# A change to a kernel

A Trainium2 kernel in Tile. Each change is traced through the code before it is run; then its result is given, and at the end why.

## The inputs

From the reference program:

~~~python
D_MODEL = 1024
BATCH = 1
SEQ = 512
DEPTH = 2
N_EVEN = (DEPTH + 1) // 2
N_ODD = DEPTH // 2
NORM_EPS = 1e-6
RG_WIDTH = D_MODEL
RG_HEADS = 8
RG_HEAD_DIM = RG_WIDTH // RG_HEADS
RG_CONV = 4
RG_C = 8.0
RG_CONV_LEFT = 2
SC_WIDTH = D_MODEL
SC_CONV = 3
SC_CONV_LEFT = 1
EVEN_IN = 2 * RG_WIDTH + 4 * SC_WIDTH
EVEN_MIX = RG_WIDTH + SC_WIDTH
GLA_HEADS = 4
GLA_KEY = D_MODEL // 2
GLA_VAL = D_MODEL
GLA_DK = GLA_KEY // GLA_HEADS
GLA_DV = GLA_VAL // GLA_HEADS
GLA_RANK = 16
GLA_NORMALIZER = 16.0
GLA_CHUNK = 64
ODD_IN = 2 * GLA_KEY + 2 * GLA_VAL + 2 * GLA_RANK
N_A_LAYERS = DEPTH // 2
N_B_LAYERS = DEPTH - N_A_LAYERS
HEAD_DIM = 64
SB_HEADS = D_MODEL // HEAD_DIM
NSA_HEADS = D_MODEL // HEAD_DIM
NSA_KV_HEADS = 4
NSA_GROUP = NSA_HEADS // NSA_KV_HEADS
N_BRANCHES = 3
ROPE_DIMS = HEAD_DIM // 4
ROPE_THETA = 500000.0
D_FF = -(-8 * D_MODEL // (3 * 256)) * 256
Q_BLOCK = 128
SEL_Q_BLOCK = 64
CMP_BLOCK = 32
CMP_STRIDE = 16
CMP_HIDDEN = 4 * HEAD_DIM
SEL_BLOCK = 64
def setup_inputs(seed=0):
    out = dict(first_inputs(seed))
    for name, value in second_inputs(seed + 1).items():
        if name != "x":
            out[name + "_2"] = value
    return out
def setup_inputs(seed=0):
    import zlib
    import numpy as np
    out = dict(_drawn_inputs(seed))
    spreads = {}
    factors = {'rg_gate_b': 8.0,
     'ffn1_norm_2': 8.0,
     'mix_norm_2': 6.218,
     'ffn2_norm_2': 8.0,
     'kv_norm_2': 8.0,
     'nsa_k_norm_2': 8.0,
     'cmp_pos_k_2': 8.0,
     'cmp_pos_v_2': 36.208,
     'nsa_q_norm_2': 8.0}
    for name, (base, spread) in spreads.items():
        noise = np.random.default_rng([zlib.crc32(name.encode()), seed]).standard_normal(out[name].shape)
        drawn = base * np.exp(spread * noise) if base else spread * noise
        out[name] = __import__('jax').numpy.asarray(drawn.astype(out[name].dtype))
    for name, factor in factors.items():
        out[name] = (out[name] * factor).astype(out[name].dtype)
    return out
~~~

## The kernel

This version passes the check below. Parts that the changes do not touch are left out, as marked.

~~~python
from contextlib import ExitStack, nullcontext
import numpy as np
import concourse.bass as bass
import concourse.tile as tile
from concourse import mybir
F32 = mybir.dt.float32
F32R = mybir.dt.float32r
AF = mybir.ActivationFunctionType
OP = mybir.AluOpType
AX = mybir.AxisListType
PSUM = bass.MemoryType.PSUM
T = 512
# ... lines 13 to 49 left out
class Kernel:
    def __init__(self, tc, A, start=None, stop=None):
        self.tc, self.nc, self.A, self.start, self.stop = tc, tc.nc, A, start, stop
    def tmp(self, w=512, dt=F32, name="tmp"):
        return self.tp.tile([128, w], dt, tag="tmp" if dt == F32 else "tmpr", name=name)
    def wload(self, src, n=2048, eng=None, high=True):
        nc = self.nc
        ws = self.sb.tile([128, n], F32, tag="ws", name="ws")
        wh = self.sb.tile([128, n], F32R, tag="wh", name="wh")
        wl = self.sb.tile([128, n], F32R, tag="wl", name="wl")
        with self.tc.high_priority() if high else nullcontext():
            nc.sync.dma_start(ws, src)
            for a in range(0, n, 1024):
                b = min(a + 1024, n)
                nc.scalar.activation(wh[:, a:b], ws[:, a:b], AF.Copy)
                (eng or nc.vector).tensor_tensor(wl[:, a:b], ws[:, a:b], wh[:, a:b].bitcast(F32), OP.subtract)
        return wh, wl
# ... lines 67 to 71 left out
    def hilo(self, src, hi, lo):
        self.nc.scalar.activation(hi, src, AF.Copy)
        self.nc.vector.tensor_tensor(lo, src, hi.bitcast(F32), OP.subtract)
    def hilo_new(self, src):
        t = [self.tmp(dt=F32R) for _ in range(2)]
        self.hilo(src, *t)
        return t
    def proj(self, w, x, width=256, nk=8, ms=None, mid=None):
        wh, wl = w
# ... lines 81 to 90 left out
        wh, wl = w
# ... lines 92 to 99 left out
    def sq_acc(self, N, src, m, s=FULL):
        nc = self.nc
        if m == 0:
            if s.start in (None, 0):
                N["acc"] = self.sb.tile([128, T], F32, tag="acc", name="acc")
            nc.scalar.activation(N["acc"][:, s], src, AF.Square)
        else:
            q = self.sb.tile([128, T], F32, tag="sq", name="sq")
            nc.scalar.activation(q[:, s], src, AF.Square)
# ... lines 109 to 119 left out
    def root(self, ps, y, t):
# ... lines 121 to 123 left out
        nc.scalar.activation(t, y, AF.Square)
        nc.vector.scalar_tensor_tensor(t, ps, 1024 * EPS, t, op0=OP.add, op1=OP.mult)
        nc.scalar.activation(y, y, AF.Copy, scale=-1.0 / 2048)
# ... lines 127 to 132 left out
        nc.vector.tensor_scalar(t, t, -0.5, 1.5, op0=OP.mult, op1=OP.add)
    def r_tok(self, R):
        nc = self.nc
        ps = self.pss.tile([128, 4, 128], F32, tag="ss", name="rt")
        for j in range(4):
            nc.tensor.transpose(ps[:, j, :], R[:, 128 * j:128 * j + 128], self.ident)
        r = self.cc["rtok"]
        nc.vector.tensor_copy(r, ps[:, :, 0])
        return r
    def xg_new(self):
        return (self.sb.tile([128, 8, T], F32R, tag="xh", name="xh"),
                self.sb.tile([128, 8, T], F32R, tag="xl", name="xl"))
    def xg(self, xg, m, g, s=FULL):
        nc = self.nc
        gc = self.prm[:, COL[g] + m:COL[g] + m + 1]
        nc.scalar.activation(xg[0][:, m, s], self.h[m][:, s], AF.Copy, scale=gc)
        nc.vector.scalar_tensor_tensor(xg[1][:, m, s], self.h[m][:, s], gc, xg[0][:, m, s].bitcast(F32),
                                       op0=OP.mult, op1=OP.subtract)
    def finish(self, m, g, s=FULL):
        if g is None:
            self.nc.sync.dma_start(self.A["out"][:, m, s], self.h[m][:, s])
            return
        if m == 0 and s.start in (None, 0):
            self.xn, self.N = self.xg_new(), {}
        self.xg(self.xn, m, g, s)
        self.sq_acc(self.N, self.h[m][:, s], m, s)
    def post(self, R, x, tag, g, nxt, s, ms=range(8)):
        nc = self.nc
        R, hp = R[:, :256], R[:, 256:]
        for m in ms:
            gc = self.prm[:, COL[g] + m:COL[g] + m + 1]
            t = self.tp.tile([128, 256], F32, tag=tag, name="xs")
            nc.sync.dma_start(t, x[:, m, s])
            h = self.h[m][:, s]
            pool = m % 2 == 0 and s == HALVES[0]
            y = h if pool else hp
            nc.vector.scalar_tensor_tensor(y, h, gc, R, op0=OP.mult, op1=OP.mult)
            (nc.gpsimd if pool else nc.vector).tensor_tensor(h, t, y, OP.add)
            self.finish(m, nxt, s)
    def out_post(self, lhs, Y, x, tags, g, nxt, ptags):
        nc = self.nc
        A, B = HALVES
        Rp = self.pj.tile([128, T], F32, tag=ptags[2], name="Rp")
        sums = [self.pj.tile([128, T], F32, tag=t, name="ss")[:, A] for t in (ptags[0], ptags[1])]
        roots = [self.sb.tile([128, T], F32, tag=t, name="root") for t in ("R", "acc")]
        sq = {}
        def out(m, s):
            ps = self.pj.tile([128, T], F32, tag="pj", name="y")
# ... lines 181 to 190 stand in the diff
            nc.tensor.matmul(sums[i], self.ones, sq.pop(m), start=start, stop=stop)
        def factor(i, R):
            y, t = (roots[i][:, s] for s in HALVES)
            nc.vector.scalar_tensor_tensor(R[:, A], t, -3072.0, y, op0=OP.add, op1=OP.mult)
            return R
        for m in range(8):
            out(m, A)
            if m in (3, 5, 7):
                total(0, m - 2, m == 3)
        a6, a7 = sq[6], sq[7]
        out(0, B)
        nc.tensor.matmul(sums[0], self.ones, a6, start=False, stop=False)
        out(1, B)
        nc.tensor.matmul(sums[0], self.ones, a7, start=False, stop=True)
        self.root(sums[0], roots[0][:, A], roots[0][:, B])
        R = factor(0, Rp)
        for m in range(2, 8):
            out(m, B)
            total(1, m - 2, m == 2)
            self.post(R, x, tags[1], g, nxt, A, range(max(m - 3, 0), m - 2) if m < 7 else range(4, 8))
        with self.tc.high_priority():
            total(1, 6)
            total(1, 7, stop=True)
            self.root(sums[1], roots[1][:, A], roots[1][:, B])
        def tail(tag, ptag):
            with self.tc.high_priority():
                R = factor(1, self.pj.tile([128, T], F32, tag=ptag, name="Rp"))
            self.post(R, x, tag, g, nxt, B)
        self.halves = tail
    def out_part(self, m, w, Y, first):
        wh, wl = w
        ps = self.pj.tile([128, T], F32, tag="pj", name="y")
        for k in range(4):
            c = slice(k * 512 + m % 4 * 128, k * 512 + m % 4 * 128 + 128)
            self.mm3(ps, (wh[:, c], wl[:, c]), Y[k], k == 0, k == 3)
        if first:
            self.nc.scalar.activation(self.h[m], ps, AF.Copy)
        else:
            self.nc.vector.tensor_tensor(self.h[m], ps, self.h[m], OP.add)
    def begin(self, ws, x, tag="pj", xs=None, extra=None):
        tags = [tag] * len(ws) if isinstance(tag, str) else tag
        out = [[self.pj.tile([128, T], F32, tag=t, name="pj") for _ in range(2)] for t in tags]
        ws = list(ws)
        halves = bool(self.halves)
        def product(n, k, s):
            wh, wl = ws[n]
            for m in range(2):
# ... lines 238 to 240 left out
        for n in range(len(ws)):
            for k in range(8):
# ... lines 243 to 247 left out
                if k == 4 and n + 1 < len(ws) and callable(ws[n + 1]):
                    ws[n + 1] = ws[n + 1]()
# ... lines 250 to 252 left out
        if halves:
            for k in range(8):
                for n in range(len(ws)):
# ... lines 256 to 262 left out
    def run(self):
        tc, nc, A = self.tc, self.nc, self.A
        with ExitStack() as stack:
            sb0 = stack.enter_context(tc.tile_pool(name="sb", bufs=1))
            self.dr = stack.enter_context(tc.tile_pool(name="dr", bufs=1, space=bass.MemoryType.DRAM))
            self.stack_ = stack
            self.sb = Bufs(sb0, {"ws": 2, "wh": 2, "wl": 2, "sq": 1, "acc": 2, "R": 1,
# ... lines 270 to 273 left out
            with tc.high_priority():
                ws, wh, wl = (self.sb.tile([128, 2048], dt, tag=t, name=t) for t, dt in (("ws", F32), ("wh", F32R), ("wl", F32R)))
                for m in range(8):
                    if m % 2 == 0:
                        nc.sync.dma_start(ws[:, 256 * m:256 * m + 512], A["ev_in"][0][:, 256 * m:256 * m + 512])
# ... lines 279 to 294 left out
            def first(m):
                s = slice(256 * m, 256 * m + 512)
                nc.scalar.activation(wh[:, s], ws[:, s], AF.Copy)
                nc.vector.tensor_tensor(wl[:, s], ws[:, s], wh[:, s].bitcast(F32), OP.subtract)
                for n in (m, m + 1):
                    self.finish(n, parts[a][2])
            self.w0 = wh, wl, first
# ... lines 302 to 311 left out
    def even(self):
        tc, nc, A, prm = self.tc, self.nc, self.A, self.prm
        POOL = (1, 5)
        self.log_exp()
        wh, wl, parts = self.w0
# ... lines 317 to 321 left out
        with tc.tile_pool(name="ev", bufs=1, reuse_waits="tile") as p0, tc.tile_pool(name="evp", bufs=1, space=PSUM, reuse_waits="tile") as pp:
            p = self.tp = Bufs(p0, {"tmp": 2, "tmpr": 2, "yh": 6, "yl": 6, "pad": 2, "sz": 3, "et": 12, "t4": 1, "th": 2,
# ... lines 324 to 370 left out
            def recurrence(i):
                G = groups[i]
                gh, gl = (p.tile([128, 1024], F32R, tag=t, name=t) for t in ("gh", "gl"))
                ws = self.sb.tile([128, 2048], F32, tag="ws", name="gs")[:, :1024]
                nc.sync.dma_start(ws, A["ev_gate"][i])
                nc.scalar.activation(gh, ws, AF.Copy)
                (nc.gpsimd if i else nc.vector).tensor_tensor(gl, ws, gh.bitcast(F32), OP.subtract)
                t4 = p.tile([128, 4, T], F32, tag="t4", name="t4")
                todo = []
                def second(m, d, t, th, a):
                    nc.vector.scalar_tensor_tensor(th, a, 1.0, th, op0=OP.add, op1=OP.mult)
                    nc.vector.tensor_scalar(a, th, -1.0, 1.0, op0=OP.mult, op1=OP.add)
                    nc.vector.scalar_tensor_tensor(t4[:, 2 * m + d, :], th, 2.0, th, op0=OP.subtract, op1=OP.mult)
# ... lines 384 to 418 left out
                for m in range(2):
# ... lines 420 to 422 left out
                    self.hilo(h, *G["Y"][m])
                    yield
            def first(i, m, ps):
# ... lines 426 to 431 left out
                self.hilo(ua, *ur)
# ... lines 433 to 444 left out
            def dense(i):
                G = groups[i]
                def products(n, w=None, ready=()):
                    w = w or self.wload(A["ev_in"][6 * i + n], eng=nc.gpsimd if n in POOL else None)
                    for m in range(2):
                        yield m, (ready[m] if m < len(ready) else self.proj(w, x, ms=[m])[0])
                def out(n):
                    w = self.wload(A["ev_out"][i - 1, n], eng=nc.gpsimd)
                    for m in range(4):
                        self.out_part(4 * n + m, w, groups[i - 1]["Y"], i == 1)
                        if m % 2:
                            yield
                if i:
                    for m, ps in products(0):
                        first(i, m, ps)
                        yield
                    w, ready = None, ()
                else:
                    pa = start()
                    w = self.wload(A["ev_in"][1], high=False)
                    ready = self.proj(w, x, ms=[0], mid=lambda: self.rstd(N))
                    for m in range(2):
                        first(i, m, pa[m])
                        if m == 0:
                            constants()
                        yield
                for m, ps in products(1, w, ready):
                    G["sz"].append(silu2(ps))
                    yield
                bs, vs = [], []
                for m, ps in products(2):
                    xb = et()
                    scaled(ps, xb)
                    bs.append(xb)
                    yield
                if i:
                    yield from out(0)
                for m, ps in products(3):
                    pad = padded(1, 3)
                    nc.vector.tensor_tensor(bs[m], bs[m], N["R"], OP.mult)
                    nc.vector.tensor_tensor(pad[:, 1:1 + T], ps, bs[m], OP.mult)
                    v = bs[m]
                    conv(pad, 3, "sc_w", 2 * i + m, None, v)
                    vs.append(v)
                    yield
                if i in (1, 2):
                    yield from out(1)
                for m, ps in products(4):
                    nc.vector.tensor_tensor(vs[m], vs[m], N["R"], OP.mult)
                    nc.vector.tensor_tensor(vs[m], ps, vs[m], OP.mult)
                    yield
                for m, ps in products(5):
                    sz = silu2(ps)
                    nc.vector.scalar_tensor_tensor(vs[m], vs[m], 0.5, sz, op0=OP.mult, op1=OP.mult)
                    G["Y"][2 + m] = [p.tile([128, T], F32R, tag=t, name=t) for t in (("yh", "yl") if i < 3 else ("uar", "uar"))]
                    self.hilo(vs[m], *G["Y"][2 + m])
                    yield
                if i == 3:
                    yield from out(1)
            groups = [{"ua": [], "ur": [], "sz": [], "Y": [None] * 4} for _ in range(4)]
# ... lines 505 to 511 stand in the diff
                            if next(r, 1):
                                steps.remove(r)
            for r in steps:
                for _ in r:
                    pass
            ws = self.sb.tile([128, 2048], F32, tag="ws", name="ws")
            nc.sync.dma_start(ws, A["ev_out"][3, 0])
            oh = p.tile([128, 4, T], F32R, tag="t4", name="oh").rearrange("p a b -> p (a b)")
            nc.scalar.activation(oh, ws, AF.Copy)
            W = []
            for k, t in enumerate(("gh", "gl")):
                c = slice(1024 * k, 1024 * k + 1024)
                ol = p.tile([128, 1024], F32R, tag=t, name="ol")
                nc.gpsimd.tensor_tensor(ol, ws[:, c], oh[:, c].bitcast(F32), OP.subtract)
                W.append((oh[:, c], ol))
            wh, wl = self.wload(A["ev_out"][3, 1])
            W += [(wh[:, :1024], wl[:, :1024]), (wh[:, 1024:], wl[:, 1024:])]
            self.w0 = self.wload(A["od_qk"][0])
            self.log_exp()
            self.out_post(lambda k, m: [t[:, 128 * m:128 * m + 128] for t in W[k]], groups[3]["Y"], A["x"], ("et", "et"), "even_post", "odd_pre", ("ss", "g", "g"))
    def odd(self):
        tc, nc, A, prm = self.tc, self.nc, self.A, self.prm
        x, N = self.xn, self.N
        with tc.tile_pool(name="od", bufs=1, reuse_waits="tile") as p0, \
                tc.tile_pool(name="odp", bufs=1, space=PSUM, reuse_waits="tile") as pp:
            p = self.tp = Bufs(p0, {"tmp": 6, "tmpr": 8, "gq": 4, "oh": 4, "ol": 4, "vh": 6, "vl": 6, "gr": 1, "qk": 4,
                                    "S": 3, "Sh": 8, "o": 2, "sm": 8})
            ps_ = self.pj = self.pss = Bufs(pp, {"pj": 2, "z": 1, "c": 3, "o": 2}, {"ss": "c"})
# ... lines 540 to 549 stand in the diff
                nc.vector.tensor_tensor(lr[:32], ps[:32], N["R"][:32], OP.mult)
                for g in (0, 64):
                    nc.scalar.activation(lrs[g:g + 32], lr[:32], AF.Copy)
                    nc.vector.tensor_tensor(lrs[g + 32:g + 64], lr[:32], lrs[:32].bitcast(F32), OP.subtract)
            def decay(h, d):
                ps = ps_.tile([128, T], F32, tag="z", name="z")
                nc.tensor.matmul(ps, wg[:, 512 * d + 128 * h:512 * d + 128 * h + 128], lrs, start=True, stop=True)
                b = prm[:, COL["b_gate"] + 4 * d + h:COL["b_gate"] + 4 * d + h + 1]
                u, z = self.tmp(), self.tmp()
                nc.scalar.activation(u, ps, AF.Abs, bias=b)
                nc.scalar.activation(u, u, AF.Exp, scale=-1.0)
                nc.scalar.activation(u, u, AF.Ln, bias=self.cc["one"][:, :1])
                nc.scalar.activation(z, ps, AF.Identity, bias=b)
                nc.vector.scalar_tensor_tensor(u, z, 0.0, u, op0=OP.min, op1=OP.subtract)
                o = slice(None) if d == 0 else slice(None, None, -1)
                nc.vector.tensor_tensor_scan(z[:, o], cg["reset"], u[:, o], 0.0, op0=OP.mult, op1=OP.add)
                mid, end = (63, 127) if d == 0 else (64, 0)
                sm = p.tile([128, 16], F32, tag="sm", name="sm")
                zb = blocks(z)
                nc.vector.tensor_tensor(blocks(u), zb, zb[:, :, mid:mid + 1].to_broadcast([128, 4, 128]), OP.subtract)
                nc.scalar.activation(sm[:, 0:4], zb[:, :, mid], AF.Exp, scale=1.0 / 16)
                nc.scalar.activation(z, u, AF.Exp, scale=1.0 / 16)
                nc.scalar.activation(u, u, AF.Exp, scale=-1.0 / 16)
                a, n = (0, 1) if d == 0 else (1, 0)
                nc.vector.tensor_tensor(sm[:, 4 + a:7 + a], zb[:, a:a + 3, end], sm[:, n:n + 3], OP.mult)
                return z, u, sm
            def scaled(h, d):
                e, u, _ = heads[h]["E"][d]
                q, k = heads[h]["qk"]
                nc.vector.tensor_tensor(u, k, u, OP.mult)
                nc.vector.tensor_tensor(e, q, e, OP.mult)
                K = [p.tile([128, T], F32R, tag="tmpr", name="gk") for _ in range(2)]
                Q = [p.tile([128, T], F32R, tag="gq", name="gq") for _ in range(2)]
                self.hilo(u, *K)
                self.hilo(e, *Q)
                heads[h]["Q"].append(Q)
                heads[h]["K"].append(K)
            def scores(h, d):
                H = heads[h]
                Q, K, u = H["Q"][d], H["K"][d], H["E"][d][1]
                pt = ps_.tile([128, 4, 128], F32, tag="c", name="kt")
                for j in range(4):
                    nc.tensor.transpose(pt[:, j, :], u[:, 128 * j:128 * j + 128], self.ident)
                KT = [p.tile([128, 4, 128], F32R, tag="tmpr", name="gt") for _ in range(2)]
                self.hilo(pt, *KT)
                ps = ps_.tile([128, 4, 128], F32, tag="c", name="A")
                for j in range(4):
                    s = slice(128 * j, 128 * j + 128)
# ... lines 598 to 603 left out
                if d:
                    nc.vector.tensor_tensor(t, H["A"][0], t, OP.add)
                    H["AT"] = [p.tile([128, T], F32R, tag="tmpr", name="at") for _ in range(2)]
                    self.hilo(t, *H["AT"])
            def state(h, d, a):
# ... lines 609 to 623 left out
                nc.scalar.activation(Sh, U, AF.Copy, scale=r[a])
                if a == 0:
                    X = p.tile([128, 256], F32, tag="S", name="S")
                    nc.scalar.activation(X, U, AF.Copy, scale=r[0])
                H["S"][d] = X
                nc.vector.scalar_tensor_tensor(Sl, U, r[a], Sh.bitcast(F32), op0=OP.mult, op1=OP.subtract)
                H["Ss"][d][n] = (Sh, Sl)
            def values(h):
                w = self.wload(A["od_v"][h])
                for j in range(4):
                    ps = self.proj_t(w, x, j)
                    f = rt[:, j:j + 1]
                    vh, vl = (p.tile([128, 256], F32R, tag=t, name=t) for t in ("vh", "vl"))
                    nc.scalar.activation(vh, ps, AF.Copy, scale=f)
                    nc.vector.scalar_tensor_tensor(vl, ps, f, vh.bitcast(F32), op0=OP.mult, op1=OP.subtract)
                    heads[h]["V"].append((vh, vl))
                    yield
            def gate(h):
                w = self.wload(A["od_r"][h])
                gr = heads[h]["gr"] = p.tile([128, 4, 256], F32, tag="gr", name="gr")
                for j in range(4):
                    ps = self.proj_t(w, x, j)
                    nc.scalar.activation(gr[:, j, :], ps, AF.Copy, scale=rt[:, j:j + 1])
                    if j < 3:
                        yield
                nc.scalar.activation(gr, gr, AF.Silu)
                self.log_exp()
                yield
            def outputs(h, half):
# ... lines 653 to 657 left out
                for j in (2 * half, 2 * half + 1):
# ... lines 659 to 664 left out
                    sq = p.tile([128, 256], F32, tag="o", name="sq")
                    nc.scalar.activation(sq, ps, AF.Square, accum_out=st[:, 0, j:j + 1])
# ... lines 667 to 670 left out
                    self.newton(ms, y, t)
                    nc.vector.tensor_tensor(y, y, t, OP.mult)
            def gated(h):
                H = heads[h]
                y, gr = H["st"][:, 2, :], H["gr"]
                pt = [ps_.tile([128, 4, 128], F32, tag="c", name="ot") for _ in range(2)]
                for j in range(4):
                    o = p.tile([128, 256], F32, tag="o", name="o")
                    nc.vector.scalar_tensor_tensor(o, H["o"][j], y[:, j:j + 1], gr[:, j, :], op0=OP.mult, op1=OP.mult)
                    for e in range(2):
                        nc.tensor.transpose(pt[e][:, j, :], o[:, 128 * e:128 * e + 128], self.ident)
                for e in range(2):
                    oh = p.tile([128, 4, 128], F32R, tag="oh", name="oh")
                    ol = p.tile([128, 4, 128], F32R, tag="ol", name="ol")
                    nc.scalar.activation(oh, pt[e], AF.Copy, scale=og[:, e:e + 1])
                    nc.vector.scalar_tensor_tensor(ol, pt[e], og[:, e:e + 1], oh.bitcast(F32), op0=OP.mult, op1=OP.subtract)
                    H["O"].append((oh.rearrange("p b t -> p (b t)"), ol.rearrange("p b t -> p (b t)")))
            def queries(h, ps=None):
                if ps is None:
                    w, ps = self.wload(A["od_qk"][h]), []
                    for m in range(2):
                        ps.append(ps_.tile([128, T], F32, tag="pj", name="pj"))
                        for k in range(8):
                            c = slice(k * 256 + m * 128, k * 256 + m * 128 + 128)
                            self.mm3(ps[m], (w[0][:, c], w[1][:, c]), (x[0][:, k, :], x[1][:, k, :]), k == 0, k == 7)
                            if k == 3 or (k == 7 and m == 0):
                                yield
                q, k = (p.tile([128, T], F32, tag="qk", name="qk") for _ in range(2))
                nc.vector.scalar_tensor_tensor(q, ps[0], 128.0 ** -0.5, N["R"], op0=OP.mult, op1=OP.mult)
                nc.vector.tensor_tensor(k, ps[1], N["R"], OP.mult)
                heads[h]["qk"] = q, k
                yield
            def out(h):
                wh, wl = self.wload(A["od_out"][h])
                for m in range(8):
                    ps = ps_.tile([128, T], F32, tag="pj", name="y")
                    for k, y in enumerate(heads[h]["O"]):
                        c = slice(k * 1024 + m * 128, k * 1024 + m * 128 + 128)
                        self.mm3(ps, (wh[:, c], wl[:, c]), y, k == 0, k == 1)
                    if h == 0:
                        nc.scalar.activation(self.h[m], ps, AF.Copy)
                    else:
                        nc.vector.tensor_tensor(self.h[m], ps, self.h[m], OP.add)
                    yield
            heads = [{"Q": [], "K": [], "KT": [], "A": [], "V": [], "S": {}, "Ss": ({}, {}), "o": [], "O": []} for _ in range(4)]
            ws = self.sb.tile([128, 1280], F32, tag="ws", name="ws")
            lrw = [p0.tile([128, 256], F32R, name=f"lrw{i}") for i in range(2)]
# ... lines 718 to 726 stand in the diff
                            low_rank)
            cg = p0.tile([128, _offsets(_CG)[1]], F32, name="cg")
            nc.sync.dma_start(cg, A["cg"])
            cg = Table(cg, _CG)
            og = p0.tile([128, 64], F32, name="og")
            nc.sync.dma_start(og[:, :2], A["od_g"])
            low_rank_parts(heads[0]["lr"])
            next(queries(0, ps[0]))
            rt = self.r_tok(N["R"])
            v0 = values(0)
            next(v0)
            heads[0]["E"] = [decay(0, d) for d in range(2)]
            next(queries(1, ps[1]))
            for _ in v0:
# ... lines 741 to 747 stand in the diff
            due.sort(key=lambda v: v[0])
            for t in range(49):
                h, i = divmod(t, 12)
                if h == 4:
                    while due:
                        next(due.pop(0)[1], None)
                if i == 0 and h:
                    gated(h - 1)
                if h == 4:
                    break
                if i < 2:
                    scaled(h, i)
                if i in (1, 2):
                    scores(h, i - 1)
                for d, a in {4: [(1, 0)], 5: [(1, 1)], 6: [(1, 2), (0, 0)], 9: [(0, 1)], 10: [(0, 2)]}.get(i, []):
                    state(h, d, a)
                if i in (7, 8) and h < 3:
                    heads[h + 1].setdefault("E", []).append(decay(h + 1, i - 7))
                if i in (8, 11):
                    outputs(h, i // 11)
                if t == 4:
                    resid = self.dr.tile([128, 8, T], F32, name="resid")
                    for m in range(8):
# ... lines 771 to 777 stand in the diff
                c = slice(k * 1024 + m * 128, k * 1024 + m * 128 + 128)
                return wh[:, c], wl[:, c]
            self.out_post(lhs, heads[3]["O"], resid, ("tmp", "qk"), "odd_post", "ffn1_0", ("c", "c", "o"))
    def sb_mixer(self):
        tc, nc, A = self.tc, self.nc, self.A
        x, N = self.xn, self.N
        with tc.tile_pool(name="sa", bufs=1, reuse_waits="tile") as p0, \
                tc.tile_pool(name="sap", bufs=1, space=PSUM, reuse_waits="tile") as pp:
            p = self.tp = Bufs(p0, {"tmp": 6, "tmpr": 8, "wt": 2, "wr": 6, "st": 12, "v": 5, "oh": 4, "ol": 4})
            ps_ = self.pj = self.pss = Bufs(pp, {"pj": 2, "z": 5, "o": 1}, {"ss": "o"})
            cs = p0.tile([128, 512], F32, name="cs")
            nc.sync.dma_start(cs, A["cs"])
            csr = p0.tile([128, 512], F32R, name="csr")
            nc.vector.tensor_copy(csr, cs)
            tri, neg, past, ident = (csr[:, 128 * j:128 * j + 128] for j in range(4))
            banks = [[(0, 0, 512)], [(1, 0, 384), (3, 384, 128)], [(2, 0, 256)]]
            place = {kb: (i, c, w) for i, bank in enumerate(banks) for kb, c, w in bank}
            heads = [{"z": {}, "L": {}, "w": {}} for _ in range(16)]
            V, O = {}, {}
            def st():
                return p.tile([128, T], F32R, tag="st", name="st")
            def logs(n, b):
                H, bank = heads[n], banks[b]
                q, kh, kl = H["qk"]
                W = sum(w for _, _, w in bank)
                z = H["z"][b] = ps_.tile([128, T], F32, tag="z", name="z")
                for i, (kb, c, w) in enumerate(bank):
                    s = slice(128 * kb, 128 * kb + 128)
                    nc.tensor.matmul(z[:, c:c + w], kh[:, s], q[:, 128 * kb:], start=i == 0, stop=False,
                                     skip_group_check=True)
                    nc.tensor.matmul(z[:, c:c + w], kl[:, s], q[:, 128 * kb:], start=False, stop=False,
                                     skip_group_check=True)
                    nc.tensor.matmul(z[:, c:c + 128], ident, past, start=False, stop=True, skip_group_check=True)
                u, L = (p.tile([128, T], F32, tag="tmp", name="lt") for _ in range(2))
                nc.scalar.activation(u[:, :W], z[:, :W], AF.Abs)
                nc.scalar.activation(u[:, :W], u[:, :W], AF.Exp, scale=-1.0)
                nc.scalar.activation(u[:, :W], u[:, :W], AF.Ln, bias=self.cc["one"][:, :1])
                nc.vector.scalar_tensor_tensor(L[:, :W], z[:, :W], 0.0, u[:, :W], op0=OP.max, op1=OP.add)
                H["L"][b] = lh, ll = [p.tile([128, T], F32R, tag="tmpr", name="lr") for _ in range(2)]
                nc.vector.tensor_copy(lh[:, :W], L[:, :W])
                nc.vector.tensor_tensor(ll[:, :W], L[:, :W], lh[:, :W].bitcast(F32), OP.subtract)
            def weights(n, b):
                H, bank = heads[n], banks[b]
                z, W = H["z"][b], sum(w for _, _, w in bank)
                for kb, c, w in bank:
                    for k2 in range(kb, 4):
                        i, c2, w2 = place[k2]
                        for t in range(2):
# ... lines 826 to 830 left out
                self.hilo(u[:, :W], wh[:, :W], wl[:, :W])
            def product(n):
# ... lines 833 to 843 left out
                nc.scalar.activation(t, o[:64], AF.Copy)
                nc.vector.tensor_tensor(t, o[64:], t, OP.add)
                nc.scalar.activation(oh, t, AF.Copy)
                nc.vector.tensor_tensor(ol, t, oh.bitcast(F32), OP.subtract)
            def values(i):
                w = self.wload(A["sb_v"][i])
                V[i] = []
                for j in range(4):
                    ps = self.proj_t(w, x, j).rearrange("p (h d) -> p h d", h=4)
                    f = rt[:, j:j + 1]
                    v = p.tile([128, 4, 2, 64], F32R, tag="v", name="v")
                    nc.scalar.activation(v[:, :, 0, :], ps, AF.Copy, scale=f)
                    nc.vector.scalar_tensor_tensor(v[:, :, 1, :], ps, f, v[:, :, 0, :].bitcast(F32), op0=OP.mult,
                                                   op1=OP.subtract)
                    V[i].append(v)
                    yield
            def pair(pr, ps=None):
                if ps is None:
                    w, ps = self.wload(A["sb_qk"][pr]), []
# ... lines 863 to 876 left out
            def out(i, ks=None):
                ks, last = ks or ((0, 1) if i < 3 else (0,)), ks
                if i not in W_out:
                    W_out[i] = self.wload(A["sb_out"][i])
                wh, wl = W_out[i]
                for m in range(8):
                    ps = ps_.tile([128, T], F32, tag="pj", name="y")
                    for k in ks:
                        s = slice(k * 1024 + m * 128, k * 1024 + m * 128 + 128)
                        self.mm3(ps, (wh[:, s], wl[:, s]), O[2 * i + k], k == ks[0], k == ks[-1])
                    nc.vector.tensor_tensor(self.h[m], ps, self.h[m], OP.add)
                    if last:
                        self.finish(m, "ffn2_0")
                    yield
            ps = self.begin([self.wload(A["sb_qk"][pr]) for pr in range(2)], x, "z")
# ... lines 892 to 900 left out
            for kind, i, n, a, b in dense:
                g = {"v": values, "q": pair, "o": out}[kind](i)
# ... lines 903 to 929 left out
    def stack(self, q, k, st, dma=False):
        nc = self.nc
        out = []
        for e in range(2):
            a, b = slice(64 * e, 64 * e + 64), slice(64 - 64 * e, 128 - 64 * e)
            qs = kh = kl = None
            if q is not None:
                qs = st()
                nc.scalar.activation(qs[a], q[a], AF.Copy)
                nc.vector.tensor_tensor(qs[b], q[a], qs[a].bitcast(F32), OP.subtract)
            if k is not None:
                kh, kl = st(), st()
                nc.scalar.activation(kh[a], k[a], AF.Copy)
                nc.vector.tensor_tensor(kl[a], k[a], kh[a].bitcast(F32), OP.subtract)
# ... lines 944 to 946 left out
                else:
                    nc.scalar.activation(kh[b], k[a], AF.Copy)
                    nc.gpsimd.tensor_tensor(kl[b], k[a], kh[a].bitcast(F32), OP.subtract)
# ... lines 950 to 955 left out
    def norm_rope(self, x, ss, cos, sin, sm, rp):
# ... lines 957 to 967 left out
        nc.vector.tensor_tensor(x1, x1, b, OP.subtract)
# ... lines 969 to 975 left out
    def heads_t(self, w, x, rt, gain, cos, sin, use, p, q, xt, tags=("pj",) * 4, wait=0):
# ... lines 977 to 981 left out
        for j in range(4):
            ps = self.proj_t(w, x, j, tags[j])
            if j % 2 == 0:
                sq = q.tile([128, T], F32, tag="sq", name="sqh").rearrange("p (h d) -> p h d", d=64)
            nc.scalar.activation(sq[:, 4 * (j % 2):4 * (j % 2) + 4], ps.rearrange("p (h d) -> p h d", d=64), AF.Square,
# ... lines 987 to 989 left out
            if j % 2:
                nc.vector.tensor_reduce(ss[:, 4 * j - 4:4 * j + 4], sq, AX.X, OP.add)
# ... lines 992 to 1007 left out
    def shared_kv(self):
        tc, nc, A, prm = self.tc, self.nc, self.A, self.prm
# ... lines 1010 to 1016 left out
        pt0 = self.late.enter_context(tc.tile_pool(name="kt", bufs=1, reuse_waits="tile"))
        pt_ = Bufs(pt0, {"xt": 2, "sm": 2, "rp": 2, "ht": 2, "hid": 2})
        with tc.tile_pool(name="kv", bufs=1, reuse_waits="tile") as p0, tc.tile_pool(name="kvq", bufs=1, space=PSUM, reuse_waits="tile") as pp:
            p = Bufs(p0, {"tmp": 4, "sq": 2, "tmpr": 4, "xs": 2, "xb": 2, "xp": 4, "vt": 1})
            self.tp = p
# ... lines 1022 to 1025 left out
            for pm in self.begin([self.wload(A["kv_w"][i]) for i in range(2)], x):
# ... lines 1027 to 1036 left out
            def values(br):
                w = self.wload(A["kv_w"][3 + 2 * br])
                vt = p.tile([128, 4, 4, 2, 64], F32R, tag="vt", name="vt")
                for j in range(4):
                    ps = self.proj_t(w, x, j).rearrange("p (g d) -> p g d", g=4)
                    vh, vl = (vt[:, :, j, i, :] for i in range(2))
                    nc.scalar.activation(vh, ps, AF.Copy, scale=rt[:, j:j + 1])
                    nc.vector.scalar_tensor_tensor(vl, ps, rt[:, j:j + 1], vh.bitcast(F32), op0=OP.mult, op1=OP.subtract)
                    if j == 3:
                        nc.sync.dma_start(self.vs[br].rearrange("g p f -> p g f"),
                                          vt.rearrange("p g j i d -> p g (j i d)").bitcast(F32))
                    yield
            def keys(br):
# ... lines 1050 to 1052 left out
                yield from self.heads_t(self.wload(A["kv_w"][2 + 2 * br]), x, rt, gains[1 + br], cos, sin, use, pt_, p,
                                        pt_.tile([128, 1024], F32, tag="xt", name="xt"))
            W2 = []
            for kind in "kv":
                ws = pt0.tile([128, 128], F32, name=f"w2{kind}")
                W2.append([pt0.tile([128, 128], F32R, name=f"w2{kind}{i}") for i in range(2)])
                nc.sync.dma_start(ws, A[f"c{kind}_w2"])
                self.hilo(ws, *W2[-1])
            def compress(i, kind):
                xs = raw[i]
                ps = self.pj.tile([128, 256], F32, tag="hid", name="hid")
                for c in range(4):
                    if c % 2 == 0:
                        w1 = self.wload(A[f"c{kind}_w1"][c // 2])
# ... lines 1067 to 1072 left out
                    self.hilo(xb, xh, xl)
# ... lines 1074 to 1088 left out
                if kind == "k":
                    hh, hl = self.tmp(256, F32R), self.tmp(256, F32R)
                    self.hilo(pt.rearrange("p e n -> p (e n)"), hh, hl)
# ... lines 1092 to 1099 left out
                    sq = self.tmp(64)
                    nc.scalar.activation(sq, po, AF.Square, accum_out=sm[:, 2, :1])
# ... lines 1102 to 1108 left out
                    self.hilo(pc, *self.kc)
                else:
                    hh = pt_.tile([128, 2, 4, 4, 32], F32R, tag="ht", name="hh")
                    hl = pt_.tile([128, 2, 4, 4, 32], F32R, tag="ht", name="hl")
                    for e in range(2):
                        src = pt[:, e, :].rearrange("p (g n) -> p g n", g=4)[:, :, None, :].to_broadcast([128, 4, 4, 32])
                        self.hilo(src, hh[:, e], hl[:, e])
# ... lines 1116 to 1121 left out
                    self.hilo(po, *self.vc)
                yield
            parts = {"k": keys(0), "K": keys(1), "v": values(0), "V": values(1),
# ... lines 1125 to 1132 left out
    def nsa(self):
        tc, nc, A = self.tc, self.nc, self.A
        x, N = self.xn, self.N
        with tc.tile_pool(name="ns", bufs=1, reuse_waits="tile") as p0, \
                tc.tile_pool(name="nsp", bufs=1, space=PSUM, reuse_waits="tile") as pp:
            p = self.tp = Bufs(p0, {"tmp": 2, "tmpr": 4, "xt": 1, "P": 9, "sm": 1, "rp": 1, "qst": 8, "kst": 6, "v": 3,
                                    "vm": 1, "c": 2, "c1": 10, "c16": 1, "b": 1, "sq": 1, "oh": 1, "ol": 1})
# ... lines 1140 to 1146 left out
            def gating():
                w = p.tile([128, 2048], F32R, tag="oh", name="w")
                wh, wl = w[:, :384], w[:, 384:768]
                ws = self.sb.tile([128, 384], F32, tag="ws", name="ws")
                with tc.high_priority():
                    nc.sync.dma_start(ws, A["ns_gate"])
                    self.hilo(ws, wh, wl)
                ps = ps_.tile([128, T], F32, tag="pj", name="gate")
# ... lines 1155 to 1159 left out
                nc.scalar.activation(t[:48], ps[:48], AF.Copy)
# ... lines 1161 to 1179 left out
            def values(g, br):
                t = p.tile([128, 4, 128], F32R, tag="v", name="v")
                nc.sync.dma_start(t.rearrange("p j d -> p (j d)").bitcast(F32), self.vs[br, g])
                return t
            def group(g):
                G = state[g] = {"q": [], "k": [keys(g, 0)], "v": [values(g, 0)]}
# ... lines 1186 to 1189 left out
                yield from self.heads_t(self.wload(A["ns_q"][g], eng=nc.gpsimd if g > 1 else None), x, rt, qg, cos, sin, use,
                                        p, p, xt, ["pj" if g else "S"] * 3 + ["pj"], 2)
            def compressed(g):
                qs = state[g]["q"]
                sc = self.tmp()
                for r in range(4):
# ... lines 1196 to 1198 left out
                    nc.scalar.activation(sc[32 * r:32 * r + 32], ps[:32], AF.Copy)
# ... lines 1200 to 1211 left out
                nc.vector.tensor_tensor(pv, pv, mx[:, :, None].to_broadcast([128, 16, 32]), OP.subtract)
# ... lines 1213 to 1228 left out
                self.hilo(pt, *C)
# ... lines 1230 to 1262 left out
            def product(u, n, kb, W):
# ... lines 1264 to 1273 left out
                if len(G["v"]) == br:
                    G["v"].append(values(g, 1))
                for i in range(2):
                    nc.tensor.matmul(o, G["v"][br][:, kb, :], W[i], start=False, stop=last and i == 1, skip_group_check=True)
                if last:
# ... lines 1279 to 1281 left out
                    nc.scalar.activation(t[:64], o[:64], AF.Copy)
# ... lines 1283 to 1287 left out
                    nc.scalar.activation(hi, b2, AF.Copy)
                    nc.vector.tensor_tensor(lo, b2, hi.bitcast(F32), OP.subtract)
            def out(hf, s):
                O = state["O"]
                for n in range(2):
                    w = W_out.get((hf, n)) or self.wload(A["ns_out"][hf, n], eng=nc.gpsimd)
                    W_out[hf, n] = w
                    wh, wl = w
                    for m in range(4):
                        ps = ps_.tile([128, T], F32, tag="pj", name="y")[:, s]
                        for k in range(4):
                            c = slice(k * 512 + m * 128, k * 512 + m * 128 + 128)
                            self.mm3(ps, (wh[:, c], wl[:, c]), (O[0][:, k, s], O[1][:, k, s]), k == 0, k == 3)
                        h = self.h[4 * n + m][:, s]
                        nc.vector.tensor_tensor(h, ps, h, OP.add)
                        if hf:
                            self.finish(4 * n + m, "ffn2_1", s)
                        yield
# ... lines 1306 to 1353 left out
    def ffn(self, f, nxt):
        tc, nc, A = self.tc, self.nc, self.A
        x, N = self.xn, self.N
        with tc.tile_pool(name=f"ffn{f}", bufs=1, reuse_waits="tile") as p0, \
                tc.tile_pool(name=f"ffnp{f}", bufs=1, space=PSUM, reuse_waits="tile") as pp:
            p = self.tp = Bufs(p0, {"uh": 6, "ul": 6, "ft": 6, "tmp": 2, "tmpr": 2})
# ... lines 1360 to 1364 left out
            for hf, n in ((0, 6), (1, 5)):
                U = []
                for j in range(n):
                    if c == 0 and callable(self.halves):
                        wa, wb = self.w0, lambda: self.wload(A[f"ffn_in{f}"][1], high=False)
                    else:
                        wa, wb = (self.wload(A[f"ffn_in{f}"][2 * c + i]) for i in range(2))
# ... lines 1372 to 1375 left out
                    for m in range(2):
# ... lines 1377 to 1384 left out
                        self.hilo(u, uh[:, m, :], ul[:, m, :])
# ... lines 1386 to 1390 left out
                for m in range(8):
                    wh, wl = self.wload(A[f"ffn_out{f}{hf}"][m], 256 * n)
# ... lines 1393 to 1406 left out
    def __init__(self, pool, bufs, same={}):
        self.pool, self.bufs, self.same = pool, bufs, same
    def tile(self, shape, dt, tag, name):
        tag = self.same.get(tag, tag)
        return self.pool.tile(shape, dt, tag=tag, name=name, bufs=self.bufs[tag])
# ... lines 1412 to 1441 left out
    I = {k: np.asarray(v) for k, v in I.items()}
# ... lines 1443 to 1477 left out
    qk = w[:, :2048].reshape(1024, 2, 8, 128).transpose(0, 2, 1, 3).reshape(1024, 2048)
# ... lines 1479 to 1500 left out
    A = {k[3:]: nc.dram_tensor(k, v.shape, mybir.dt.from_np(v.dtype), kind="ExternalInput").ap() for k, v in a.items()}
# ... lines 1502 to 1507 left out
~~~

## The check

Each version is built for the chip and then run in the instruction-level simulator with its race detector on. The run must end, and the outputs must be finite and agree with the reference within bounds. A version can fail by a data race, a semaphore race, a deadlock, NaN or inf, wrong values, a read of memory that it has not written, or a refusal by the build. The simulator fills memory that was never written with NaN and refuses most reads of bytes that still belong to an earlier tile. Tile gives a tile its slot at its first write; tiles of one tag take their slots in the order in which the code first writes them, while other ready work may be reordered; a deadlock over slots is found when the kernel is built. The race detector takes semaphore waits and drains, with what follows from them, as order. Queue order serves between TensorE's matmuls and transposes, except in the row-tile case below; on another engine it does not order a compute instruction's write after an earlier compute instruction's read, whatever the distance. It also counts as data races, when nothing orders them, two engines on one PSUM bank and 32-partition quadrant, reads included; two matmuls from different row tiles of one tiling mode into one bank and quadrant; and two Pool instructions in which different Q7 cores both read or both write the same 16 partitions, the cores being counted from each operand's start partition. A wait on an engine's compute instruction covers its earlier compute instructions. Most reads of SBUF or PSUM bytes last written under another tensor's name are refused, padding included.

## Change 1, to the kernel above

~~~diff
--- before.py
+++ after.py
@@ -181,10 +181,10 @@
             for k, y in enumerate(Y):
                 self.mm3(ps[:, s], lhs(k, m), [t[:, s] for t in y], k == 0, k == len(Y) - 1)
             h = self.h[m][:, s]
+            q = sq[m] = self.tp.tile([128, 256], F32, tag=tags[0], name="sqy")
             with self.tc.high_priority() if s == B else nullcontext():
                 nc.vector.tensor_tensor(h, ps[:, s], h, OP.add)
-            q = sq[m] = self.tp.tile([128, 256], F32, tag=tags[0], name="sqy")
-            nc.scalar.activation(q, h, AF.Square)
+                nc.scalar.activation(q, h, AF.Square)
             if s == A and m % 2 and m < 7:
                 nc.gpsimd.tensor_tensor(q, q, sq[m - 1], OP.add)
         def total(i, m, start=False, stop=False):
@@ -505,7 +505,7 @@
             steps = []
             for i in range(4):
                 for n, _ in enumerate(dense(i)):
-                    if n == 2:
+                    if n == (3 if i == 1 else 2):
                         steps.append(recurrence(i))
                     if steps:
                         for r in steps[:1]:
@@ -540,10 +540,13 @@
             def blocks(t):
                 return t.rearrange("p (b t) -> p b t", t=128)
             def low_rank():
+                self.hilo(wlr[:, :256], *lrw)
                 ps = ps_.tile([128, T], F32, tag="z", name="lr")
                 for k in range(8):
                     s = slice(32 * k, 32 * k + 32)
                     self.mm3(ps[:32], (lrw[0][:, s], lrw[1][:, s]), (x[0][:, k, :], x[1][:, k, :]), k == 0, k == 7)
+                nc.scalar.activation(wg, wlr[:, 256:], AF.Copy)
+                nc.vector.tensor_tensor(wg[64:], wlr[64:, 256:], wg[64:].bitcast(F32), OP.subtract)
                 heads[0]["lr"] = ps
             def low_rank_parts(ps):
                 lr = self.tmp()
@@ -718,9 +721,7 @@
             wg = p0.tile([128, 1024], F32R, name="wg")
             lrs = p0.tile([128, T], F32R, name="lrs")
             nc.sync.dma_start(ws, A["od_lr"])
-            self.hilo(ws[:, :256], *lrw)
-            nc.scalar.activation(wg, ws[:, 256:], AF.Copy)
-            nc.vector.tensor_tensor(wg[64:], ws[64:, 256:], wg[64:].bitcast(F32), OP.subtract)
+            wlr = ws
             if self.start == "odd":
                 self.w0 = self.wload(A["od_qk"][0])
             ps = self.begin([self.w0, lambda: self.wload(A["od_qk"][1], high=False)], x, ("pj", "o"), ("tmp", "c"),
@@ -741,7 +742,7 @@
                 pass
             dense = [(gate(0), 4, 0, 3), (queries(2), 4, 4.5, 12), (values(1), 4, 10, 16), (gate(1), 4, 16, 20),
                      (out(0), 8, 20, 22), (queries(3), 4, 19, 25), (values(2), 4, 24, 27.5), (gate(2), 4, 25, 34),
-                     (out(1), 8, 31, 36.5), (values(3), 4, 36, 39), (gate(3), 4, 41.5, 46.5), (out(2), 8, 44.5, 53)]
+                     (out(1), 8, 31, 36.5), (values(3), 4, 36, 39), (gate(3), 4, 41.5, 46.5), (out(2), 8, 45.5, 55)]
             due = []
             for g, n, a, b in dense:
                 due += [(a + (b - a) * i / n, g) for i in range(n)]
@@ -771,7 +772,7 @@
                         nc.sync.dma_start(resid[:, m, :], self.h[m])
                 if t == 46:
                     wh, wl = self.wload(A["od_out"][3])
-                    self.w0 = self.wload(A["ffn_in0"][0])
+                    self.w0 = self.wload(A["ffn_in0"][0], eng=nc.gpsimd)
                 while due and due[0][0] < t + 1:
                     next(due.pop(0)[1], None)
             def lhs(k, m):
~~~

### Trace

1. The hunks in order.
 - Hunk 1 (`out_post.out`): `q`'s `tile()` call moves up, and the `AF.Square` into `q` moves inside the `high_priority()` block used when `s == B`. Tag `tags[0]` is "et" in even and "tmp" in odd.
 - Hunk 2 (`even`): `recurrence(1)` is appended at `n == 3` instead of `n == 2`. Tags touched include ws, gh, gl, t4, sz, et, yh/yl.
 - Hunk 3 (`low_rank`): the split of the low-rank weights into `lrw`, and the writes of `wg`, move into the callback.
 - Hunk 4: the old splits are removed and `wlr = ws` is added.
 - Hunk 5: `out(2)` goes from span 44.5–53 to 45.5–55.
 - Hunk 6: the load of `ffn_in0[0]` uses `eng=nc.gpsimd` for the subtraction into `wl`.

2. Hunk 1, data. `tensor_tensor(h, ps[:, s], h, OP.add)` on Vector writes h, then `activation(q, h, AF.Square)` on Scalar reads it. Both are traced in that order, so the read-after-write edge remains and priority cannot invert it. For `s == A` the context is `nullcontext()`, so the pair is unchanged. The Pool add `tensor_tensor(q, q, sq[m - 1], OP.add)` is limited to `s == A` and still follows both squares. `sq[m]` is assigned before `total` pops it.

3. Hunk 1, slots. Does the early `tile()` call change who gets a slot first? A slot is given at first write, and q's first write is still the Square. Between the old and new `tile()` positions only h is written, which belongs to another tile. The order of first writes in "et" is therefore the same: eight A squares, B0, B1, B2, then the residual tiles of `post` and the remaining B squares. In odd, `post` uses "qk", so "tmp" has only the squares here.

4. Hunk 1, release. With 6 "tmp" slots in odd, A's q0, q2 and q4 are freed by the Pool adds, and q1, q3 and q5 by `total(0, 1)`, `total(0, 3)` and `total(0, 5)`. At B0 only a6 and a7 are surely held. Their matmuls follow `out(0, B)` and `out(1, B)`, so B0 and B1 need two more slots: 4 of 6. Later each `total(1, m - 2)` frees one, so about three are live. A high-priority Square without a slot waits while the matmuls that free one need nothing from it. No cycle closes.

5. Hunk 2, count. `dense(0)` yields 12 times (2 + 2 + 2 + 2 + 2 + 2, with no `out`). `dense(1)` yields 16: six products of two, and two `out` of two. `dense(2)` also yields 16. Numbering all yields in sequence, i=1 begins at 12 and i=2 at 28. `for r in steps[:1]` advances only the oldest recurrence, once per yield. Recurrence 0 starts at 2, and its Y must be complete before `out(0)` of i=1, which runs after yield 17. So its last Y must come by its 16th advance, a bound the unchanged part of the code already satisfies.

6. Hunk 2, does group 1's Y come too late? If recurrence 0 ends before 14, recurrence 1 now starts at 15; if it ends later, the start scarcely moves. `out(0)` of i=2 reads `groups[1]["Y"]` after yield 33. From 15 to 33 are 19 advances against the 16 bound; a start at 19 with 15 advances is the crowded case, but there the start comes from recurrence 0 and the change does not shift it. In the case the change does shift, the recurrence is short. A `None` in Y is thus not created. Its inputs `G["ua"]` and `G["ur"]` come from `first` at n = 0 and 1, before n = 3.

7. Hunk 2, slots. The first segment takes ws for `ev_gate`. At n = 2 and n = 3 alike it falls after the load of `products(1)` and before that of `products(2)`, so the order in "ws" is unchanged. For yh/yl (6): group 0 holds 4 until `out(1)` at 22–23, and recurrence 1 adds 2, making 6; the dense Y of group 1 comes at 26–27, after the release. For sz (3): group 1's two plus one transient from `products(5)`, 3 of 3. The et allocations of later segments move by one yield against `bs`; the bodies are left out, so that total cannot be formed. Both sets of et tiles overlapped before as well: `bs` lives from n = 4 to 15.

8. Hunks 3 and 4, names and shapes. `wlr` is a local of `odd`, bound before `self.begin(...)` runs the callback, so the closure finds it. `wlr[:, :256]` matches `lrw` [128, 256], and `wlr[:, 256:]` is 1024 wide like `wg`. `wg[64:]` and `wlr[64:, 256:]` both start at partition 64, so the two SBUF inputs share a quadrant, as the Trainium skill's Vector page asks. `lrw` is written before the `mm3` loop; `wg`'s first matmul is in `decay`, called after `begin` returns.

9. Hunks 3 and 4, is `od_lr`'s staging tile held too long? "ws" has 2 slots. The sequence is `ev_out[3,0]`, `ev_out[3,1]`, `od_qk[0]`, `od_lr`, `od_qk[1]`, `od_v[0]`. The load of `od_qk[1]` needs one slot free, and `od_qk[0]`'s staging is read by its own split. `od_v[0]` needs a slot that `od_lr` or `od_qk[1]` frees; `od_lr`'s readers are now in `low_rank`, and `values(0)` is called after `begin`. For their input the splits need only the DMA of `od_lr`, and they need no later tile of tag "ws", so no cycle. Where `begin` calls `extra` is left out, but it is inside `begin`. With `start == "odd"`, `od_qk[1]` could take `od_lr`'s slot, yet the splits still depend on nothing behind it; that is not the full run.

10. Hunk 5. Entries are 45.5 + 1.1875·i: 45.5, 46.69, 47.875, 49.06 … 53.8. The first is due at t = 45 (45.5 < 46), after `gate(3)`'s last at 45.25 and before the loads at t = 46. The order of wh/wl is thus still `gate(3)`, `out(2)`, `od_out[3]`, `ffn_in0[0]`. At t = 48 `while due` runs the rest before `gated(3)`, so all eight adds to `self.h` are traced before `out_post`. `heads[2]["O"]` exists from `gated(2)` at t = 36.

11. Hunk 6. The third pair, `ffn_in0[0]`, waits for the wh/wl slots of `out(2)`, freed by matmuls later in the text but needing only O[2], pj and h adds on Vector. Could Pool stall on itself? The Pool work after it in `out_post` is not needed by `out(2)`'s matmuls, so there is no loop. The operands ws, wh and wl are SBUF, which Pool may reach; PSUM is not involved. Both 1024-column chunks span 128 partitions, so each core keeps its own 16 and no core mismatch arises. Tile supplies the waits on the Scalar copy and for later readers.

12. Weighing. No fault is found. The riskiest new access is the delayed read of `wlr` in `low_rank`, since a later tile of tag "ws" may wait for its slot; it is closed by the splits needing only the DMA of `od_lr` for their input and no later tile of tag "ws". The residual doubt is slot pressure in "et" from hunk 2, in lines left out. The forecast is a pass.

Verdict before the run: it passes the check (chance of passing: 86 in 100).

### Result

The version passed the check. It also gave the right result on a Trainium2 chip.

## Why change 1 passed

A near version deadlocked:

~~~text
DeadlockException: Deadlock detected!
Tile xs_5926 (needed by I-5927, InstDMACopy from kernel.py::165) is waiting for a slot of tag 'qk' of pool 'od' (bufs=4); all of that tag's slots are held by xs_5845, xs_5866, xs_5886, xs_5906.
Tile wh_5580 (needed by I-5583, InstActivation from kernel.py::64) is waiting for a slot of tag 'wh' (without tag= or offset=, a tile's tag is its name) of pool 'sb' (bufs=2); all of that tag's slots are held by wh_5564, wh_5572.
Tile ws_6281 (needed by I-6284, InstDMACopy from kernel.py::61) is waiting for a slot of tag 'ws' (without tag= or offset=, a tile's tag is its name) of pool 'sb' (bufs=2); all of that tag's slots are held by ws_5579, ws_6079.
[cut]
~~~

From that version to this one:

~~~diff
--- before.py
+++ after.py
@@ -743,5 +743,5 @@
             dense = [(gate(0), 4, 0, 3), (queries(2), 4, 4.5, 12), (values(1), 4, 10, 16), (gate(1), 4, 16, 20),
                      (out(0), 8, 20, 22), (queries(3), 4, 19, 25), (values(2), 4, 24, 27.5), (gate(2), 4, 25, 34),
-                     (out(1), 8, 31, 36.5), (values(3), 4, 36, 39), (gate(3), 4, 41.5, 46.5), (out(2), 8, 46.5, 54.5)]
+                     (out(1), 8, 31, 36.5), (values(3), 4, 36, 39), (gate(3), 4, 41.5, 46.5), (out(2), 8, 45.5, 55)]
             due = []
             for g, n, a, b in dense:
~~~

The easy break is the order in which `out(2)` and the `t == 46` block claim wh and wl, two slots each. At t = 46 the code loads `A["od_out"][3]` and `A["ffn_in0"][0]` before `while due and due[0][0] < t + 1:`.

In the near version `(out(2), 8, 46.5, 54.5)` is first due at t = 46, so its `self.wload(A["od_out"][h])` comes third. Here `45.5` is below 46, so it runs at t = 45 and claims its pair first. The earlier `44.5` also ran before that block.

The message fits: `wh_5580` waits while `wh_5564` and `wh_5572` hold both slots. Likely these are `out(2)`'s weight, `od_out[3]` and `ffn_in0[0]`; `ws_5579`, one number below, is likely `out(2)`'s staging tile, held because its split cannot start.

The cycle, likely: `od_out[3]` is freed by `out_post`'s matmuls. Those need "pj" slots, freed by `nc.vector.tensor_tensor(h, ps[:, s], h, OP.add)`, which follows `out(2)`'s add into `self.h`. `xs_5926`, waiting on 'qk', is likely `post` stalled behind the same `h`. The deciding rule, first-write order within one tag, comes from the check's description; the message shows the held slots.

The trace in hindsight. Step 10 decided it: `45.5` is due at t = 45, so the order is gate(3), out(2), od_out[3], ffn_in0[0]. Step 11 added that the ffn pair then waits only for `out(2)`.

Step 3 is false where it says "B0, B1, B2, then the residual tiles of `post`": at m = 2 the range is `range(max(m - 3, 0), m - 2)`, which is empty, so B3's square also precedes the first residual tile. The unchanged order it concludes still holds.

Step 12 ranked the `wlr` read as riskiest, yet the near run broke at hunk 5. Steps 6 and 7 rested partly on the left-out bodies of `recurrence`; the pass settles their doubts about Y and "et" for the build and simulator.

To carry over. When a scheduled step that loads weights is moved in time, compute the trip of its first load and check that it still claims its slots before a fixed-trip block that loads the same tag for later consumers.
